# A change to a kernel

A Trainium2 kernel in Tile. Each change is traced through the code before it is run; then its result is given, and at the end why.

## The inputs

From the reference program:

~~~python
D_MODEL = 1024
BATCH = 1
SEQ = 256
DEPTH = 2
F32 = jnp.float32
CTX_LEN = 256
GRID_W = 64
N_EVEN = (DEPTH + 1) // 2
N_ODD = DEPTH // 2
N_MOD = 6
NORM_EPS = 1e-6
ML_HEADS = 4
ML_DH = 128
ML_W = ML_HEADS * ML_DH
ML_CHUNK = 64
AT_HEADS = 8
AT_KV = 2
AT_G = AT_HEADS // AT_KV
AT_DH = 64
AT_W = AT_HEADS * AT_DH
AT_KVW = AT_KV * AT_DH
Q_BLOCK = 128
ROPE_THETA = 10000.0
ROPE_NF = AT_DH // 4
EV_SPLITS = (ML_W, 2 * ML_W, 3 * ML_W, 4 * ML_W, 4 * ML_W + 4 * ML_HEADS,
             4 * ML_W + 4 * ML_HEADS + AT_W, 4 * ML_W + 4 * ML_HEADS + AT_W + AT_KVW)
EV_IN = 4 * ML_W + 4 * ML_HEADS + AT_W + 2 * AT_KVW
EV_MIX = ML_W + AT_W
S5_W = 512
S5_GSIZE = 16
S5_GROUPS = S5_W // S5_GSIZE
S5_N = 64
S5_CHUNK = 128
SSD_HEADS = 8
SSD_P = 64
SSD_W = SSD_HEADS * SSD_P
SSD_G = 2
SSD_N = 128
SSD_CONV = 3
SSD_CHUNK = 128
SSD_CONV_CH = SSD_W + 2 * SSD_G * SSD_N
OD_SPLITS = (S5_W, S5_W + SSD_W, S5_W + SSD_W + SSD_CONV_CH)
OD_MIX = S5_W + SSD_W
MOE_GROUPS = 4
~~~

The reference program's inputs, by name, type and shape:

~~~text
x: float32 [1, 256, 1024]
c: float32 [1, 1024]
ctx: float32 [1, 256, 1024]
c_ctx: float32 [1024]
ada_w: float32 [2, 1024, 6144]
ada_b: float32 [2, 6144]
norm_mix: float32 [2, 1024]
norm_ffn: float32 [2, 1024]
ev_w_in: float32 [1, 1024, 2832]
ev_w_out: float32 [1, 1024, 1024]
ml_gate_b: float32 [1, 16]
ml_norm: float32 [1, 512]
at_q_norm: float32 [1, 64]
at_k_norm: float32 [1, 64]
od_w_in: float32 [1, 1024, 2064]
od_w_out: float32 [1, 1024, 1024]
s5_a_re: float32 [1, 2, 32, 64]
s5_a_im: float32 [1, 2, 32, 64]
s5_log_dt: float32 [1, 2, 32]
s5_b_re: float32 [1, 2, 32, 64, 16]
s5_b_im: float32 [1, 2, 32, 64, 16]
s5_c_re: float32 [1, 2, 32, 16, 64]
s5_c_im: float32 [1, 2, 32, 16, 64]
s5_d: float32 [1, 512]
s5_glu_w: float32 [1, 512, 512]
s5_glu_b: float32 [1, 512]
ssd_conv_w: float32 [1, 3, 1024]
ssd_conv_b: float32 [1, 1024]
ssd_dt_bias: float32 [1, 2, 8]
ssd_a_log: float32 [1, 2, 8]
ssd_d: float32 [1, 8]
ssd_norm: float32 [1, 512]
moe_gr_w: float32 [2, 1024, 4]
moe_gr_b: float32 [2, 4]
moe_er_w: float32 [2, 1024, 16]
moe_er_b: float32 [2, 16]
moe_w_gate: float32 [2, 16, 1024, 512]
moe_w_up: float32 [2, 16, 1024, 512]
moe_w_down: float32 [2, 16, 512, 1024]
~~~

## The kernel

This version passes the check below. Parts that the changes do not touch are left out, as marked.

~~~python
import math
from itertools import chain
from contextlib import ExitStack, contextmanager
import concourse.bass as bass
import concourse.tile as tile
from concourse import mybir
from concourse._compat import with_exitstack
from concourse.bass import ds
F32 = mybir.dt.float32
F32R = mybir.dt.float32r
BF = mybir.dt.bfloat16
I32 = mybir.dt.int32
# ... lines 13 to 15 left out
AX = mybir.AxisListType
PSUM = bass.MemoryType.PSUM
DRAM = bass.MemoryType.DRAM
D = 1024
KD = 8
T = 512
NT = 4
EPS = 1e-6
NEG = -1.0e30
class Net:
    def __init__(self, ctx, tc, a):
        self.tc, self.nc, self.a = tc, tc.nc, a
        self.n, self.shsc, self.md, self.mcol, self.bgw, self.pools = 0, {}, {}, {}, iter(()), []
        ctx.enter_context(tc.manual_schedule(engines={mybir.EngineType.SP}))
        self.const = ctx.enter_context(tc.tile_pool(name="const", bufs=1))
        self.dr = ctx.enter_context(tc.tile_pool(name="dr", bufs=1, space=DRAM))
    @contextmanager
    def sub(self, name, **sb):
        with self.tc.tile_pool(name=name, bufs=1, reuse_waits="tile") as p:
            self.pools.append((p, sb))
            yield
            self.pools.pop()
    @contextmanager
    def phase(self, name, ps, **sb):
        with self.tc.tile_pool(name=name + "s", bufs=2, reuse_waits="tile") as self.sm, self.sub(name, **sb), \
                self.tc.tile_pool(name=name + "p", bufs=1, space=PSUM, reuse_waits="tile") as self.pp:
            self.npb = ps
            yield
    def nm(self, s):
        self.n += 1
        return f"{s}_{self.n}"
    def t(self, tag, shape, dt=F32):
        p, sb = next(x for x in reversed(self.pools) if tag in x[1])
        if isinstance(sb[tag], str):
# ... lines 50 to 55 stand in the diff
        (eng or self.nc.vector).tensor_sub(lo, src, hi.bitcast(F32))
    def mm3(self, p, x, y, first, last):
        mm = self.nc.tensor.matmul
        mm(p, x[0], y[0], start=first, stop=False)
        mm(p, x[0], y[1], start=False, stop=False)
        mm(p, x[1], y[0], start=False, stop=last)
    def rsqrt(self, out, v, scale=1.0):
# ... lines 63 to 68 left out
        for it in range(3):
# ... lines 70 to 73 left out
            nc.vector.scalar_tensor_tensor(zn, t, 3.0, z, op0=ALU.subtract, op1=ALU.mult)
            z, f = zn, f * -2.0
        nc.vector.tensor_scalar(out, z, scale / f, None, op0=ALU.mult)
    def setup(self):
        nc, c = self.nc, self.const
# ... lines 79 to 83 left out
        nc.gpsimd.iota(jp, pattern=[[1, 128]], base=0, channel_multiplier=-1,
                       allow_small_or_imprecise_dtypes=True)
        self.ident = c.tile([128, 128], F32, name="ident")
        nc.vector.tensor_scalar(self.ident, jp, 0.0, None, op0=ALU.is_equal)
# ... lines 88 to 90 left out
    def load_x(self):
        self.xs = [self.const.tile([128, 2, D], F32, name=self.nm("x"), tag="x", bufs=2) for _ in range(2)]
        return [self.nc.sync.dma_start(self.xs[g], self.a[nm][0].rearrange("(i p) f -> p i f", p=128))
                for g, nm in enumerate(("ctx", "x"))]
    def x(self, i):
        return self.xs[i // 2][:, i % 2, :]
    def ada_part(self, l, v):
# ... lines 98 to 100 left out
        for k in range(KD):
            for h in range(2):
                w = self.t("w", [128, D])
                nc.sync.dma_start(w, src[:, k, 2048 * v + D * h:2048 * v + D * h + D])
# ... lines 105 to 113 left out
    def ada_a(self, l):
        nc = self.nc
        cols = self.sm.tile([128, 3, KD], F32, name=self.nm("acol"), tag="acol", bufs=1)
        for i in range(2):
            nc.sync.dma_start(cols[:, i, :], self.a["ada_b"][l, i * D:(i + 1) * D].rearrange("(p k) -> p k", k=KD))
# ... lines 119 to 125 left out
        for b in range(4):
            if b % 2:
                nc.scalar.copy(rows[:, b * 128:(b + 1) * 128], p[:, b * 128:(b + 1) * 128])
            else:
                nc.vector.tensor_copy(rows[:, b * 128:(b + 1) * 128], p[:, b * 128:(b + 1) * 128])
            nc.tensor.transpose(ptv[:, b, :], rows[:, b * 128:(b + 1) * 128], self.ident)
        sh = self.const.tile([128, 2, KD], F32, name=self.nm("sh"), tag="shc", bufs=2)
        sc = self.const.tile([128, 2, KD], F32, name=self.nm("sc"), tag="scc", bufs=2)
        v4 = pt.rearrange("q (b j r) -> q j b r", b=4, j=4)
        for o, j, c in ((sc, 2, 1), (sh, 0, 0)):
# ... lines 136 to 138 left out
            if c:
                nc.vector.tensor_mul(sc, sc, cols[:, 2, None, :].to_broadcast([128, 2, KD]))
        self.shsc[l] = sh, sc
    def ada_b(self, l):
        nc = self.nc
        self.mcol[l] = self.const.tile([128, 2, 2, KD], F32, name=self.nm("mcol"), tag="mcol", bufs=2)
        md = self.md[l] = self.dr.tile([2, 4096], F32, name=self.nm("mod"))
        for b in range(2):
# ... lines 147 to 158 left out
            for q in range(4):
                nc.tensor.transpose(pt[:, q * 128:(q + 1) * 128], bias[:, q * 128:(q + 1) * 128], self.ident)
# ... lines 161 to 164 left out
            for r in range(2):
                nc.gpsimd.dma_start(md[r, b * 2048:(b + 1) * 2048].rearrange("(j f) -> j f", j=4), bias[r:r + 97:32, :])
            yield
    def bg(self, n=1000):
        for _ in range(n):
            with self.tc.high_priority():
# ... lines 171 to 176 left out
    def bcast(self, md, r, v, *hold):
        t = self.t("s4", [128, D])
        ap = md[r:r + 1, v * D:(v + 1) * D]
        self.after(self.nc.gpsimd.dma_start(t, ap.to_broadcast([128, D])), *hold)
        return t
    def rstd(self, tiles):
        nc = self.nc
        n = len(tiles)
        ss = self.sm.tile([128, n], F32, name=self.nm("ss"), tag="ss")
        for j, i in enumerate(tiles):
            scr = self.t("s2", [128, D], BF)
            nc.scalar.activation(scr, self.x(i), AF.Square, accum_out=ss[:, j:j + 1])
        v = self.sm.tile([128, n], F32, name=self.nm("vv"), tag="vv")
        nc.vector.tensor_scalar(v, ss, 1.0 / D, EPS, op0=ALU.mult, op1=ALU.add)
# ... lines 191 to 193 left out
    def xnT(self, out, chunked=False, mid=lambda: None):
        nc = self.nc
        rs = [self.rstd((i,)) for i in range(NT)]
        for g in range(2):
            xn = []
            for i in range(2):
                t = self.t("s4", [128, D])
                nc.vector.tensor_scalar(t, self.x(2 * g + i), rs[2 * g + i], None, op0=ALU.mult)
                xn.append(t.rearrange("q (d b) -> q b d", b=KD))
# ... lines 203 to 205 left out
                p = self.ps(tag=("ps", "a", "b")[kp % 3])
# ... lines 207 to 222 left out
    def h1T(self, out, xT, sh, sc, chunked=False):
# ... lines 224 to 234 left out
ML_H = 4
# ... lines 236 to 243 left out
class Even(Net):
# ... lines 245 to 261 left out
        self.rt = self.t("rt", [128, 2, 2, 2, 64])
# ... lines 263 to 288 left out
    def attn_prep(self, ax, i, qT, kT, va):
        nc = self.nc
        ss = self.sm.tile([128, 10], F32, name=self.nm("qss"), tag="qss")
# ... lines 292 to 300 left out
        kp = self.t("kp", [128, 128])
        for j, (c0, nh) in enumerate(((16, 8), (528, 2))):
            src = ax[:, c0:c0 + 64 * nh]
            dst = self.t("s2", [128, 512])[:, :64 * nh]
# ... lines 305 to 307 left out
            else:
                t = self.t("s2", [128, 512])[:, :64 * nh]
                s4 = src.rearrange("p (h r s f) -> p h r s f", r=2, s=2, f=16)
# ... lines 311 to 405 left out
    def mlstm(self, cols, nM, qT, kT, v1, hh):
        nc = self.nc
        ss = self.sm.tile([128, NT, ML_H], F32, name="mss", bufs=1)
        scr = self.t("scr", [128, 128])
        for h in range(ML_H):
            W = []
            for d in range(2):
# ... lines 413 to 432 left out
                W.append((w, offs, where))
            for sb in range(4):
# ... lines 435 to 437 left out
                for d in range(2):
                    w, offs, _ = W[d]
                    for _, a, b in e_pieces(d, sb):
                        n, off = (b - a) * 128, offs[sb, a]
                        nc.vector.tensor_mul(w[:, off:off + n], w[:, off:off + n], s[:, a * 128 - t0:b * 128 - t0])
            for tb in range(4):
                pn = self.ps([128, 2, 129], "b")
                for d in range(2):
                    w, _, where = W[d]
# ... lines 447 to 455 left out
                t = self.t("s2", [128, 128])
                nc.scalar.activation(t, pn[:, 0, 0:128], AF.Copy, scale=den[:, 2, 0:1])
                nc.vector.scalar_tensor_tensor(hh[:, tb, h, :], pn[:, 1, 0:128], den[:, 2, 1:2], t, op0=ALU.mult, op1=ALU.add)
                nc.scalar.activation(scr, hh[:, tb, h, :], AF.Square, accum_out=ss[:, tb, h:h + 1])
        def fin(mixM):
            v = self.sm.tile([128, NT, ML_H], F32, name="mv", bufs=1)
            nc.vector.tensor_scalar(v, ss, 1.0 / 128, EPS, op0=ALU.mult, op1=ALU.add)
            r = self.sm.tile([128, NT, ML_H], F32, name="mr", bufs=1)
            self.rsqrt(r, v)
            for tb in range(4):
                p = self.ps(tag="b")
                for h in range(ML_H):
                    nc.vector.tensor_scalar(hh[:, tb, h, :], hh[:, tb, h, :], r[:, tb, h:h + 1], None, op0=ALU.mult)
                    nc.tensor.transpose(p[:, h * 128:(h + 1) * 128], hh[:, tb, h, :], self.ident)
# ... lines 470 to 472 left out
    def even(self, hT, bg):
        nc, src = self.nc, self.a["ev_w_in"][0]
        bg = iter(bg)
        qTa, kv = (self.const.tile([128, n, T], F32, name=self.nm("x"), tag="x", bufs=2) for n in (4, 2))
        kTa, va = kv[:, 0, :], kv[:, 1, :].rearrange("p (i d) -> p i d", i=NT)
        gp = self.t("s2", [128, NT, 128])
        nc.gpsimd.memset(gp, 0.0)
        ax = [self.t("s4", [128, 784]) for _ in range(NT)]
        for j, (c0, c1) in enumerate(((0, 262), (262, 524), (524, 784))):
            w = self.in_w(src, 2048 + c0, 2048 + c1)
            for i in range(NT):
                p = self.ps([128, c1 - c0])
                self.nat(p, hT, w, i)
                if (i + j) % 2:
                    nc.scalar.copy(ax[i][:, c0:c1], p)
# ... lines 488 to 493 left out
        mlg = self.t("rt", [128, 512])
        nc.gpsimd.dma_start(mlg, self.a["ml_norm"].to_broadcast([128, 512]))
        mixA = [self.t("mA", [128, 4, T], F32R) for _ in range(2)]
# ... lines 497 to 500 left out
        for j, dst in enumerate((qT, kT)):
            for hp in range(2):
                w = self.in_w(src, 512 * j + 256 * hp, 512 * j + 256 * hp + 256)
                for h in range(2 * hp, 2 * hp + 2):
                    p = self.ps()
                    self.tra(p, hT, w, (h % 2) * 128)
                    if j:
                        nc.vector.tensor_scalar(dst[:, h, :], p, 128 ** -0.5, None, op0=ALU.mult)
                    else:
                        nc.scalar.copy(dst[:, h, :], p)
# ... lines 511 to 532 left out
        mixM = [self.t("hT", [128, 4, T], F32R) for _ in range(2)]
# ... lines 534 to 536 left out
    def out_proj0(self, mix):
# ... lines 538 to 540 left out
        ws = []
        for c, tags in enumerate((("wh", "wl"), ("wh", "wl"), ("hT", "hT"), ("m8", "m8"))):
            f = slice(256 * c, 256 * c + 256)
# ... lines 544 to 546 left out
            ws.append(self.split_w(loads, 256, tags, hold=(self.lastW, self.lastP)))
        def mm(p, i, c4):
            for k in range(KD):
                self.mm3(p, self.hk(mix, k, slice(i * 128, i * 128 + 128)), [z[:, k, :] for z in ws[c4]], k == 0, k == KD - 1)
        self.out_proj(mm, 0, range(NT), (self.lastP,))
    def out_proj(self, mm, l, tiles, hold):
        nc, g = self.nc, {}
        conds = sorted({0 if i < 2 else 1 for i in tiles})
        for r in conds:
            g[r] = self.bcast(self.md[l], r, 0, *hold)
        self.moe_prep(l, len(tiles), conds, hold)
        for j, i in enumerate(tiles):
            r = 0 if i < 2 else 1
            ss = self.sm.tile([128, 4], F32, name=self.nm("ss"), tag="ss")
            lg = self.ps([128, 20], "o")
            for c4 in range(4):
                c = slice(c4 * 256, c4 * 256 + 256)
                p = self.ps([128, 256], ("ps", "a")[c4 % 2])
                mm(p, i, c4)
                with self.tc.high_priority():
# ... lines 567 to 573 stand in the diff
            self.even_consts()
            first = self.ada_a(0)
            for _ in range(8):
                next(first)
            self.load_x()
            for _ in range(8):
                next(first)
            xT = [self.t("m8", [128, 4, T]) for _ in range(2)]
            self.xnT(xT)
            next(first, None)
            self.bgw = chain(self.ada_b(0), self.ada_a(1), self.ada_b(1))
            mix = self.even(self.h1T(self.h1_tiles(), xT, *self.shsc[0]), EVEN_BG)
# ... lines 586 to 601 left out
NE = 16
class Moe(Even):
    def moe_consts(self):
        nc, c = self.nc, self.const
        self.tri = c.tile([128, 128], BF, name="tri")
        nc.vector.tensor_scalar(self.tri, self.jp, 0.0, None, op0=ALU.is_gt)
# ... lines 608 to 614 stand in the diff
        nc.gpsimd.iota(self.irow, pattern=[[1, 4], [0, 16]], base=0, channel_multiplier=0, allow_small_or_imprecise_dtypes=True)
        self.w4 = c.tile([128, 4], F32, name="w4")
        nc.gpsimd.iota(self.w4, pattern=[[-1, 4]], base=4, channel_multiplier=0, allow_small_or_imprecise_dtypes=True)
    def first_max(self, v, nt):
        nc = self.nc
        m = self.sm.tile([128, nt], F32, name=self.nm("fm"), tag="fm", bufs=4)
        nc.vector.tensor_reduce(m, v, axis=AX.X, op=ALU.max)
        k = self.sm.tile([128, nt, 4], F32, name=self.nm("fk"), tag="fk")
        nc.vector.tensor_tensor(k, v, m[:, :, None].to_broadcast([128, nt, 4]), op=ALU.is_equal)
        nc.vector.tensor_mul(k, k, self.w4[:, None, :].to_broadcast([128, nt, 4]))
        km = self.sm.tile([128, nt], F32, name=self.nm("fn"), tag="fn")
        nc.vector.tensor_reduce(km, k, axis=AX.X, op=ALU.max)
        oh = self.sm.tile([128, nt, 4], F32, name=self.nm("foh"), tag="foh", bufs=3)
        nc.vector.tensor_tensor(oh, k, km[:, :, None].to_broadcast([128, nt, 4]), op=ALU.is_equal)
# ... lines 629 to 635 stand in the diff
        rb = self.sm.tile([128, 20], F32, name=self.nm("rb"), tag="rb", bufs=1)
        nc.sync.dma_start(rb[:, 0:4], self.a["moe_gr_b"][l:l + 1, :].to_broadcast([128, 4]))
        nc.sync.dma_start(rb[:, 4:20], self.a["moe_er_b"][l:l + 1, :].to_broadcast([128, 16]))
        cols = self.mcol[l]
        self.rwA, self.rcst, self.As = {}, {}, {}
        for c in conds:
# ... lines 642 to 646 left out
            self.rcst[c] = self.sm.tile([128, 20], F32, name=self.nm("rcst"), tag=f"rcst{c}", bufs=1)
            nc.vector.tensor_add(self.rcst[c], p, rb)
            t = self.t("m8", [128, 2, D])
            for v in (2, 1):
# ... lines 651 to 657 stand in the diff
        q = self.ps([128, 2, 128], "b")
        xT = self.t("s2", [128, 2, 128])
        for k in range(2):
            nc.tensor.transpose(q[:, k, :], x[:, chunk * 256 + k * 128:chunk * 256 + k * 128 + 128], self.ident)
        nc.vector.tensor_copy(xT, q)
        for k in range(2):
            kk = 2 * chunk + k
            nc.tensor.matmul(p, xT[:, k, :], self.rwA[c][:, kk, :], start=(kk == 0), stop=(kk == KD - 1))
        if chunk < 3:
            return
        v = self.sm.tile([128, 2], F32, name=self.nm("vv"), tag="vv")
        nc.vector.tensor_reduce(v[:, 0:1], ss, axis=AX.X, op=ALU.add)
        nc.vector.tensor_scalar(v[:, 1:2], v[:, 0:1], 1.0 / D, EPS, op0=ALU.mult, op1=ALU.add)
# ... lines 671 to 681 stand in the diff
        ge = sm.tile([128, nt, 4], F32, name=self.nm("ge"), tag="ge")
        nc.vector.tensor_sub(ge, lg[:, :, 0:4], bc(gm[:, :, None], 128, nt, 4))
        nc.scalar.activation(ge, ge, AF.Exp)
        gs = sm.tile([128, 2, nt], F32, name=self.nm("gs"), tag="gs")
        nc.vector.tensor_reduce(gs[:, 0, :], ge, axis=AX.X, op=ALU.add)
        pr = sm.tile([128, nt, 4, 4], F32, name=self.nm("pr"), tag="pr")
        nc.vector.tensor_mul(pr, lg[:, :, 4:20].rearrange("p n (g i) -> p n g i", g=4), bc(ohg[:, :, :, None], 128, nt, 4, 4))
        e1 = sm.tile([128, nt, 4], F32, name=self.nm("e1"), tag="e1")
        nc.vector.tensor_reduce(e1, pr.rearrange("p n g i -> p n i g"), axis=AX.X, op=ALU.add)
# ... lines 691 to 694 left out
        w = self.const.tile([128, 2, nt], F32, name=self.nm("wj"), tag="wj", bufs=1)
        ex = sm.tile([128, nt], F32, name=self.nm("ex"), tag="ex")
        nc.vector.tensor_sub(ex, m2, m1)
        nc.scalar.activation(ex, ex, AF.Exp)
# ... lines 699 to 705 stand in the diff
                                 bc(oh[:, :, None, :], 128, nt, 4, 4))
            OH.append(o)
        sel = sm.tile([128, nt, 16], BF, name=self.nm("sel"), tag="sel")
        nc.vector.tensor_add(sel, OH[0], OH[1])
        pr_ = self.ps([128, nt + 1, 16], "tr")
        for i in range(nt + 1):
            for j in range(min(i, nt)):
# ... lines 713 to 734 stand in the diff
        for j in range(2):
            for i in range(nt):
                o = sm.tile([128, C], BF, name=self.nm("oh"), tag="ohs", bufs=4)
                nc.vector.tensor_scalar(o, self.slot[:, :C], self.rank[j][:, i:i + 1], float(-C * rnd), op0=ALU.subtract, op1=ALU.is_equal)
                nc.tensor.matmul(p, o, self.V[j][:, i, :], start=(j == 0 and i == 0), stop=(j == 1 and i == nt - 1))
# ... lines 740 to 753 left out
    def expert_w(self, l, e, eng=None):
        nc, a = self.nc, self.a
        eng = eng or nc.sync
        gu = [[self.t("w", [128, 4, 512]) for _ in range(2)] for _ in range(2)]
        wd = [self.t("w", [128, 2, D]) for _ in range(2)]
        for h in range(2):
            for t, nm in zip(gu, ("moe_w_gate", "moe_w_up")):
                eng.dma_start(t[h], a[nm][l, ds(e, 1)].rearrange("o (p h k) f -> p (o h) k f", h=2, k=4)[:, h])
        for h in range(2):
            eng.dma_start(wd[h], a["moe_w_down"][l, ds(e, 1)].rearrange("o (h p k) f -> (o h) p k f", h=2, k=2)[h])
        return (lambda k: gu[0][k // 4][:, k % 4, :], lambda k: gu[1][k // 4][:, k % 4, :], lambda h, k: wd[h][:, k, :])
    def gather(self, gi, C):
        nc = self.nc
        xg = self.t("xg", [C, D])
        nc.gpsimd.indirect_dma_start(out=xg, out_offset=None, in_=self.h2d[:, :],
                                     in_offset=bass.IndirectOffsetOnAxis(ap=gi, axis=0))
        xv = xg.rearrange("q (d b) -> q b d", b=KD)
        xT = self.t("xT", [128, KD, C])
        for q in range(2):
            p = self.ps([128, 4, C], "x")
            for k in range(4):
                nc.tensor.transpose(p[:, k, :], xv[:, 4 * q + k, :], self.ident[:C, :C])
            if q:
                nc.scalar.copy(xT[:, 4:8, :], p)
            else:
                nc.vector.tensor_copy(xT[:, 0:4, :], p)
        return xT
    def expert_up(self, xT, ws, C):
        nc = self.nc
        wg, wu, _ = ws
        P = self.ps(tag="gu")
        Q = self.ps([128, 256], "gu") if C > 64 else None
        for k in range(KD):
            for j in range(4):
                nc.tensor.matmul(P[32 * j:32 * j + 32, :], xT[:, k, 32 * (j % 2):32 * (j % 2) + 32], (wg, wu)[j // 2](k),
                                 start=(k == 0), stop=(k == KD - 1))
            for j in range(4 if C > 64 else 0):
                nc.tensor.matmul(Q[32 * j:32 * j + 32, :], xT[:, k, 64:96], (wg, wu)[j // 2](k)[:, (j % 2) * 256:(j % 2) * 256 + 256],
                                 start=(k == 0), stop=(k == KD - 1))
        act = []
        for p, n in ((P, 512), (Q, 256))[:1 + (C > 64)]:
            s = self.t("s2", [64, 512])[:, :n]
            nc.scalar.activation(s, p[0:64, :], AF.Silu)
            nc.vector.tensor_mul(s, s, p[64:128, :])
            act.append(s)
        return act
    def expert_down(self, act, ws, si, C):
        nc, wd = self.nc, ws[2]
        tr = self.ps([128, 384], "tr")
        n1 = 384 if C > 64 else 256
        for n in range(4):
            h, kk = divmod(n, 2)
            nc.tensor.transpose(tr[:, n * 64:n * 64 + 64], act[0][:, h * 256 + kk:(h + 1) * 256:2], self.ident[0:64, 0:64])
        for kk in range(2 if C > 64 else 0):
            nc.tensor.transpose(tr[:, 256 + kk * 64:320 + kk * 64], act[1][:, kk::2], self.ident[0:64, 0:64])
        aT = self.t("aT", [128, 384])
        nc.vector.tensor_copy(aT[:, :n1], tr[:, :n1])
        O = self.ps(tag="o")
        O2 = self.ps([128, 256], "o") if C > 64 else None
        for n in range(4):
            h, kk = divmod(n, 2)
            for j in range(4):
                hf, b = divmod(j, 2)
                nc.tensor.matmul(O[32 * j:32 * j + 32, :], aT[:, n * 64 + 32 * b:n * 64 + 32 * b + 32], wd(h, kk)[:, hf * 512:hf * 512 + 512],
                                 start=(n == 0), stop=(n == 3))
            o = 256 + kk * 64 + 32 * h
            for c in range(4 if C > 64 else 0):
                nc.tensor.matmul(O2[32 * c:32 * c + 32, :], aT[:, o:o + 32], wd(h, kk)[:, c * 256:c * 256 + 256],
                                 start=(n == 0), stop=(n == 3))
        y = self.t("y2", [128, 512])
        nc.scalar.copy(y, O)
# ... lines 825 to 829 left out
    def scatter(self, y, idx, n):
        rows = self.yd.rearrange("t (c f) -> (t c) f", f=n)
        st = self.nc.gpsimd.indirect_dma_start(out=rows, out_offset=bass.IndirectOffsetOnAxis(ap=idx, axis=0), in_=y, in_offset=None,
# ... lines 833 to 835 left out
        self.scats.append(st)
    def overflow(self, l, nt, C, ci):
        nc = self.nc
        rounds = range(1, -(-nt * 128 // C))
# ... lines 840 to 845 stand in the diff
                gi, si = self.slots(nt, C, r, "o")
                nc.gpsimd.dma_start(gt[:, r - 1, :].rearrange("e c -> c e"), gi)
                for b in range(g):
                    nc.gpsimd.dma_start(st[:, r - 1, :, b].rearrange("e p -> p e"), si[:, b, :])
            with self.tc.For_i(0, NE) as e:
                ws = self.expert_w(l, e)
                gi = self.sm.tile([C, R], I32, name=self.nm("ogi"), tag="ogi", bufs=1)
                nc.gpsimd.dma_start(gi, gt[ds(e, 1)].rearrange("o r c -> c (o r)"))
                si = self.sm.tile([128, R, g], I32, name=self.nm("osi"), tag="osi", bufs=1)
                nc.gpsimd.dma_start(si, st[ds(e, 1)].rearrange("o r p b -> p (o r) b"))
                for r in range(R):
# ... lines 857 to 868 stand in the diff
        xT = [self.gather(gi[:, 0:1], C)]
        ws[1] = self.expert_w(l, 1, nc.scalar)
        xT.append(self.gather(gi[:, 1:2], C))
        act = None
        for e in range(NE + 1):
            if e < NE:
                if e + 2 < NE:
                    with self.tc.high_priority(offset=600):
                        xT.append(self.gather(gi[:, e + 2:e + 3], C))
                if e not in ws:
                    ws[e] = self.expert_w(l, e)
            if e:
                self.expert_down(act, ws[e - 1], [si[:, b, e - 1:e] for b in range(2)], C)
            if e < NE:
                act = self.expert_up(xT[e], ws[e], C)
# ... lines 884 to 891 stand in the diff
                g[r] = self.t("s4", [128, D])
                nc.sync.dma_start(g[r], self.md[l][r:r + 1, 3 * D:4 * D].to_broadcast([128, D]))
            y = self.t(tags[j], [128, 2, D])
            nc.sync.dma_start(y, self.yd[j * 256:(j + 1) * 256, :].rearrange("(p j) f -> p j f", j=2))
            nc.scalar.activation(y[:, 0, :], y[:, 0, :], AF.Copy, scale=w[:, 0, j:j + 1])
            nc.vector.scalar_tensor_tensor(y[:, 0, :], y[:, 1, :], w[:, 1, j:j + 1], y[:, 0, :], op0=ALU.mult, op1=ALU.add)
            nc.vector.tensor_mul(y[:, 0, :], y[:, 0, :], g[r])
            nc.vector.tensor_add(self.x(i), self.x(i), y[:, 0, :])
    def moe0(self):
# ... lines 901 to 910 stand in the diff
class Odd(Moe):
    def sm_t(self, shape, tag, dt=F32, bufs=1):
        return self.sm.tile(list(shape), dt, name=self.nm(tag), tag=tag, bufs=bufs)
    def exp_acc(self, out, x):
# ... lines 915 to 919 left out
        nc.vector.tensor_scalar(t[1], t[1], 12582912.0, None, op0=ALU.subtract)
# ... lines 921 to 941 left out
    def sincos(self, s, c, th):
        nc, sh = self.nc, list(th.shape)
        k, r, q = (self.sm_t(sh, f"sc{i}") for i in range(3))
        nc.vector.tensor_scalar(k, th, 1.0 / (2 * PI), 12582912.0, op0=ALU.mult, op1=ALU.add)
        nc.vector.tensor_scalar(k, k, 12582912.0, None, op0=ALU.subtract)
# ... lines 947 to 956 left out
    def cmul(self, o, a, b, t, eng=None):
        e, t = eng or (self.nc.vector,) * 2, (t * 2)[:2] if isinstance(t, list) else [t, t]
# ... lines 959 to 964 left out
    def odd_loads(self):
        nc, a = self.nc, self.a
        self.br = self.t("cy", [128, 2, 32, 16])
        for j, nm in enumerate(("s5_b_re", "s5_b_im")):
# ... lines 969 to 973 left out
        for j, nm in enumerate(("s5_a_re", "s5_a_im")):
# ... lines 975 to 980 left out
    def s5_params(self):
        nc, raw, br, ld = self.nc, self.raw, self.br, self.ld
        p = self.ps([128, 2, 32], "tr")
        for j in range(2):
            nc.tensor.transpose(p[:, j, :], raw[:, j, :], self.ident[:32, :32])
# ... lines 986 to 1023 left out
        tt = self.t("cy", [128, 32, 16])
# ... lines 1025 to 1038 left out
    def s5_v(self, d):
        V = [self.t("v", [128, 16, 8, 16]) for _ in range(2)]
        tmp = self.t("cy", [128, 16, 8, 16])
        pb = []
        for r in range(2):
# ... lines 1044 to 1046 left out
            pb.append(v[:, :, :, None].to_broadcast([128, 16, 8, 16]))
        b = [self.bb[:, r, d * 16:(d + 1) * 16, None, :].to_broadcast([128, 16, 8, 16]) for r in range(2)]
        self.cmul(V, pb, b, tmp)
        return V
    def s5_min(self, V, tags):
# ... lines 1052 to 1066 left out
        p = self.ps([128, 128], "tr")
# ... lines 1068 to 1091 left out
                p = self.ps([128, 240], "ps")
# ... lines 1093 to 1140 left out
        for hf in range(2):
# ... lines 1142 to 1224 left out
        for hf in range(2):
# ... lines 1226 to 1261 left out
        p = self.ps([128, 8, 4], "tr")
# ... lines 1263 to 1290 left out
    def ssd_dt(self, hT, R):
# ... lines 1292 to 1294 left out
        wd = self.t("wh", [128, KD, 128], F32R)
# ... lines 1296 to 1302 left out
        dr = self.t("s2", [32, 512])
# ... lines 1304 to 1359 left out
    def ssd_in(self, hT, R):
# ... lines 1361 to 1395 left out
        for i in range(2):
# ... lines 1397 to 1399 left out
            nc.scalar.copy(z[:, i, :], p)
    def ssd(self, R, mix):
        nc = self.nc
        xs, Bn, dt = R["xs"], R["B"], R["dt"]
        H = {}
        sts = self.t("xsT", [128, 2, 2, 512])
        for d in range(2):
            order = (0, 1, 2) if d == 0 else (1, 0, 3)
            st = sts[:, d]
            for n, i in enumerate(order):
                xw = self.t("s2", [128, 512])
                nc.vector.tensor_mul(xw.rearrange("p (h e) -> p h e", h=8), xs[:, i, :].rearrange("p (h e) -> p h e", h=8),
# ... lines 1412 to 1417 left out
                if n == 0:
                    nc.scalar.copy(o, p)
                else:
                    q = st[:, 0, :]
                    t = self.t("s2", [128, 512])
# ... lines 1423 to 1426 left out
        ss = self.sm_t([128, 2], "sss", bufs=1)
        ys = []
        for i in range(2):
# ... lines 1430 to 1437 left out
            for h in range(SH):
                nc.tensor.matmul(py[:, h * 64:(h + 1) * 64], L[:, h, :], xs[:, 2 + i, h * 64:(h + 1) * 64], start=True, stop=True)
            y = self.t("s2", [128, 512])
            nc.gpsimd.tensor_mul(y.rearrange("p (h e) -> p h e", h=8), xs[:, 2 + i, :].rearrange("p (h e) -> p h e", h=8),
                                 self.sdk[:, :, None].to_broadcast([128, 8, 64]))
            nc.vector.tensor_add(y, y, py)
            for d in range(2):
# ... lines 1445 to 1448 left out
                t = self.t("s2", [128, 512])
# ... lines 1450 to 1453 left out
            scr = self.t("s2", [128, 512])
            nc.scalar.activation(scr, y, AF.Square, accum_out=ss[:, i:i + 1])
            v, r = self.sm_t([128, 1], "sv"), self.sm_t([128, 1], "sr")
            nc.vector.tensor_scalar(v, ss[:, i:i + 1], 1.0 / 512, EPS, op0=ALU.mult, op1=ALU.add)
# ... lines 1458 to 1460 left out
            for k in range(4):
                self.lastS = nc.tensor.transpose(p[:, k * 128:(k + 1) * 128], y[:, k * 128:(k + 1) * 128], self.ident)
            nc.scalar.copy(mix[:, :, i * 128:(i + 1) * 128], p.rearrange("p (k t) -> p k t", k=4))
# ... lines 1464 to 1473 left out
    def odd_tables(self):
# ... lines 1475 to 1483 left out
        for d in range(2):
            self.sV.append(self.s5_v(d))
            yield
    def layer1(self):
        nc = self.nc
        self.cad = self.dr.tile([4, 128, 2048], F32, name="cad")
        self.ed = self.dr.tile([16, 8, 4, 240], F32, name="ed")
        with self.phase("O", dict(ps=3, a=2, b=2, o=1), xs=1, s2=5, s4=2, nz=1, sng=1, scr=1, oc=1, LL=1, xsT=1, acsb=1):
            xT = self.t("xs", [128, KD, T])
            with self.sub("O0", ca=4, ct=1, cu=1, y=1, E="xsT"):
                ctn = self.t("s2", [128, 2, 16, 16])
# ... lines 1495 to 1497 left out
                self.combine(0, range(NT), ("xsT", "nz", "acsb", "y"))
                xT = [xT[:, 0:4], xT[:, 4:8]]
                self.xnT(xT, True, lambda: self.s5_intra(ca, ctn))
            with self.sub("OA", hT=4, w=2, zT="s4"):
                with self.sub("O1", wh=2, wl=1):
                    hT = self.h1_tiles()
                    w = self.u_w(0)
                    self.h1T(hT, xT, *self.shsc[1], True)
                    self.odd_consts()
                    self.ssd_loads()
                    xs = self.t("xs", [128, 2, 2, 2 * SEGS, 16])
                    U = self.s5_u(hT, w)
                with self.sub("O2", wh=3, wl=3, sct=2):
                    R = {}
                    self.ssd_dt(hT, R)
                    for d in range(2):
                        self.s5_x(d, mi[d], U, xs[:, d])
                    self.ssd_in(hT, R)
                    self.s5_scan(xs)
                    mixS = self.t("acsb", [128, 4, 256])
                    self.ssd(R, mixS)
            with self.sub("OC", ca=4, mt=2, mix5=1, gl=1, gT=1, wp="bc", wr=2, m8="ca"):
# ... lines 1520 to 1523 left out
                self.s5_glu(self.s5_y(U, xs, ca, mt), gw, mix5)
                self.out_proj1((mix5, mixS), wo)
    def out_w1(self):
        nc, wo = self.nc, self.a["od_w_out"][0]
        ws = []
        for c in range(4):
            w, f = self.t("v", [128, KD, 256]), slice(256 * c, 256 * c + 256)
# ... lines 1531 to 1533 left out
            ws.append(w)
        return ws
    def out_proj1(self, mix, ws):
        def mm(p, i, c4):
            for k in range(KD):
                self.nc.tensor.matmul(p, mix[k // 4][:, k % 4, i * 128 - 256:i * 128 - 128], ws[c4][:, k, :], start=(k == 0), stop=(k == KD - 1))
        self.out_proj(mm, 1, (2, 3), (self.lastY,))
@with_exitstack
def trunk_kernel(ctx: ExitStack, tc: tile.TileContext, a, out):
    net = Odd(ctx, tc, a)
    net.setup()
    net.moe_consts()
    net.layer0()
# ... lines 1547 to 1554 stand in the diff
        "s5_d", "s5_glu_w", "s5_glu_b",
        "ssd_conv_w", "ssd_conv_b", "ssd_dt_bias", "ssd_a_log", "ssd_d", "ssd_norm",
        "moe_gr_w", "moe_gr_b", "moe_er_w", "moe_er_b", "moe_w_gate", "moe_w_up", "moe_w_down"]
def kernel(**inputs):
    import numpy as np
# ... lines 1560 to 1567 left out
    out = nc.dram_tensor("out_0_dram", (1, 256, D), F32, kind="ExternalOutput").ap()
# ... lines 1569 to 1572 left out
~~~

## The check

Each version is built for the chip and then run in the instruction-level simulator with its race detector on. The run must end, and the outputs must be finite and agree with the reference within bounds. A version can fail by a data race, a semaphore race, a deadlock, NaN or inf, wrong values, a read of memory that it has not written, or a refusal by the build. The simulator fills memory that was never written with NaN and refuses most reads of bytes that still belong to an earlier tile. Tile gives a tile its slot at its first write; tiles of one tag take their slots in the order in which the code first writes them, while other ready work may be reordered; a deadlock over slots is found when the kernel is built.

## Change 1, to the kernel above

~~~diff
--- before.py
+++ after.py
@@ -50,6 +50,8 @@
             return self.t(sb[tag], shape, dt)
         return p.tile(list(shape), dt, name=self.nm(tag), tag=tag, bufs=sb[tag])
     def ps(self, shape=(128, 512), tag="ps", dt=F32):
+        if isinstance(self.npb[tag], str):
+            tag = self.npb[tag]
         return self.pp.tile(list(shape), dt, name=self.nm("ps"), tag=tag, bufs=self.npb[tag])
     def split(self, hi, lo, src, eng=None):
         self.nc.scalar.copy(hi, src)
@@ -567,7 +569,7 @@
                     t = self.t("s2", [128, 256])
                     nc.vector.tensor_mul(t, p, g[r][:, c])
                     nc.vector.tensor_add(self.x(i)[:, c], self.x(i)[:, c], t)
-                    self.moe_norm(j, i, c4, ss, lg)
+                    self.moe_norm(l, j, i, c4, ss, lg)
     def layer0(self):
         with self.phase("E", dict(ps=2, a=2, b=2, o=1, d=1), w=5, wh=2, wl=2, mA=2, m8=4, og=4, hT=4, s2=6, s4=4, nM=2, ab=1, ag=1, gateb=1, idr=1, kp=1,
                         mk=1, rt=1, scr=1):
@@ -608,7 +610,7 @@
         self.ones = c.tile([128, 128], BF, name="ones")
         nc.gpsimd.memset(self.ones, 1.0)
         self.slot = c.tile([128, 96], F32, name="slot")
-        nc.gpsimd.iota(self.slot, pattern=[[1, 96]], base=0, channel_multiplier=0, allow_small_or_imprecise_dtypes=True)
+        nc.gpsimd.iota(self.slot, pattern=[[1, 96]], base=1, channel_multiplier=0, allow_small_or_imprecise_dtypes=True)
         self.pcol = c.tile([128, 2], F32, name="pcol")
         nc.gpsimd.iota(self.pcol, pattern=[[1, 2]], base=1, channel_multiplier=2, allow_small_or_imprecise_dtypes=True)
         self.irow = c.tile([128, 4, 16], F32, name="irow")
@@ -629,7 +631,10 @@
         return oh, m
     def moe_prep(self, l, nt, conds, hold):
         nc = self.nc
-        self.h2d = self.dr.tile([nt * 128, D], F32, name=self.nm("h2d"))
+        if l == 0:
+            self.h2d = self.dr.tile([nt * 128, D], F32, name=self.nm("h2d"))
+        else:
+            self.hN = self.const.tile([128, nt, D], F32, name=self.nm("x"), tag="x", bufs=2)
         rw = self.sm.tile([128, KD, 20], F32, name=self.nm("rw"), tag="rw", bufs=1)
         nc.sync.dma_start(rw[:, :, 0:4], self.a["moe_gr_w"][l].rearrange("(k p) e -> p k e", k=KD))
         nc.sync.dma_start(rw[:, :, 4:20], self.a["moe_er_w"][l].rearrange("(k p) e -> p k e", k=KD))
@@ -651,7 +656,7 @@
                 self.after(nc.sync.dma_start(t[:, 2 - v, :], self.md[l][c:c + 1, v * D:(v + 1) * D].to_broadcast([128, D])), *hold)
             self.As[c] = t[:, 0, :], t[:, 1, :]
         self.lg = self.const.tile([128, nt, 20], F32, name=self.nm("lg"), tag="lg", bufs=1)
-    def moe_norm(self, j, i, chunk, ss, p):
+    def moe_norm(self, l, j, i, chunk, ss, p):
         nc, x, c = self.nc, self.x(i), (0 if i < 2 else 1)
         scr = self.t("scr", [128, 256], BF)
         nc.scalar.activation(scr, x[:, chunk * 256:chunk * 256 + 256], AF.Square, accum_out=ss[:, chunk:chunk + 1])
@@ -671,11 +676,12 @@
         r = self.sm.tile([128, 1], F32, name=self.nm("rstd"), tag="rstd1")
         self.rsqrt(r, v[:, 1:2])
         nc.vector.scalar_tensor_tensor(self.lg[:, j, :], p, r, self.rcst[c], op0=ALU.mult, op1=ALU.add)
-        h = self.t("s4", [128, D])
+        h = self.t("s4", [128, D]) if l == 0 else self.hN[:, j, :]
         nc.vector.scalar_tensor_tensor(h, x, r, self.As[c][0], op0=ALU.mult, op1=ALU.mult)
         nc.vector.tensor_add(h, h, self.As[c][1])
-        nc.gpsimd.dma_start(self.h2d[j * 128:(j + 1) * 128, :], h)
-    def route(self, lg, nt, C):
+        if l == 0:
+            nc.gpsimd.dma_start(self.h2d[j * 128:(j + 1) * 128, :], h)
+    def route(self, lg, nt):
         nc, sm = self.nc, self.sm
         bc = lambda ap, *s: ap.to_broadcast(list(s))
         ohg, gm = self.first_max(lg[:, :, 0:4], nt)
@@ -699,7 +705,7 @@
         nc.vector.scalar_tensor_tensor(gs[:, 1, :], ex, 1.0, gs[:, 0, :], op0=ALU.add, op1=ALU.mult)
         nc.vector.reciprocal(w[:, 0, :], gs[:, 1, :])
         nc.vector.tensor_mul(w[:, 1, :], w[:, 0, :], ex)
-        OH = []
+        self.OH = OH = []
         for oh in (oh1, oh2):
             o = sm.tile([128, nt, 16], F32, name=self.nm("OH"), tag="OH")
             nc.vector.tensor_mul(o.rearrange("p n (g i) -> p n g i", g=4), bc(ohg[:, :, :, None], 128, nt, 4, 4),
@@ -713,22 +719,27 @@
                 nc.tensor.matmul(pr_[:, i, :], self.ones, sel[:, j, :], start=(j == 0), stop=(i == nt and j == nt - 1))
             if i < nt:
                 nc.tensor.matmul(pr_[:, i, :], self.tri, sel[:, i, :], start=(i == 0), stop=True)
-        self.V, self.rank = [], []
-        for j in range(2):
-            t = sm.tile([128, nt, 16], F32, name=self.nm("rt"), tag="rtmp")
-            nc.vector.tensor_mul(t, OH[j], pr_[:, 0:nt, :])
-            rk = sm.tile([128, nt], F32, name=self.nm("rk"), tag="rk")
-            nc.vector.tensor_reduce(rk, t, axis=AX.X, op=ALU.add)
-            V = sm.tile([128, nt, 32], BF, name=self.nm("V"), tag="V")
-            nc.vector.tensor_scalar(V[:, :, 0:16], OH[j], self.pcol[:, j:j + 1], None, op0=ALU.mult)
-            nc.vector.tensor_mul(V[:, :, 16:32], OH[j], self.irow[:, 0:nt, :])
-            self.V.append(V)
-            self.rank.append(rk)
+        self.R1 = sm.tile([128, nt, 16], F32, name=self.nm("R1"), tag="R1", bufs=1)
+        nc.vector.scalar_tensor_tensor(self.R1, pr_[:, 0:nt, :], 1.0, sel, op0=ALU.add, op1=ALU.mult)
         cm = sm.tile([128, 2], F32, name=self.nm("cm"), tag="cm")
         nc.vector.tensor_reduce(cm[:, 0:1], pr_[:, nt, :], axis=AX.X, op=ALU.max)
         ci = sm.tile([128, 1], I32, name=self.nm("ci"), tag="ci", bufs=1)
         nc.vector.tensor_copy(ci, cm[:, 0:1])
         return w, ci
+    def ranks(self, nt, V=True):
+        nc, sm = self.nc, self.sm
+        self.V, self.rank = [], []
+        for j in range(2):
+            t = sm.tile([128, nt, 16], F32, name=self.nm("rt"), tag="rtmp")
+            nc.vector.tensor_mul(t, self.OH[j], self.R1)
+            rk = sm.tile([128, nt], F32, name=self.nm("rk"), tag="rk")
+            nc.vector.tensor_reduce(rk, t, axis=AX.X, op=ALU.add)
+            self.rank.append(rk)
+            if V:
+                v = sm.tile([128, nt, 32], BF, name=self.nm("V"), tag="V")
+                nc.vector.tensor_scalar(v[:, :, 0:16], self.OH[j], self.pcol[:, j:j + 1], None, op0=ALU.mult)
+                nc.vector.tensor_mul(v[:, :, 16:32], self.OH[j], self.irow[:, 0:nt, :])
+                self.V.append(v)
     def slots(self, nt, C, rnd, tag=""):
         nc, sm = self.nc, self.sm
         p = self.ps([C, 32], "tr")
@@ -840,6 +851,8 @@
         R, g = len(rounds), 1 + (C > 64)
         cnt = nc.values_load(ci[0:1, 0:1], min_val=0, max_val=nt * 128)
         with self.tc.If(cnt > C):
+            if l:
+                self.to_dram(nt)
             gt = self.dr.tile([NE, R, C], I32, name=self.nm("gt"))
             st = self.dr.tile([NE, R, 128, g], I32, name=self.nm("st"))
             for r in rounds:
@@ -857,12 +870,25 @@
                     xT = self.gather(gi[:, r:r + 1], C)
                     self.scats = []
                     self.expert_down(self.expert_up(xT, ws, C), ws, [si[:, r, b:b + 1] for b in range(g)], C)
+            if l:
+                self.combine(l, (2, 3), ("cy", "cy"), {1: self.g1})
         self.scats = []
+    def to_dram(self, nt):
+        nc = self.nc
+        self.ranks(nt)
+        self.h2d = self.dr.tile([nt * 128, D], F32, name=self.nm("h2d"))
+        self.yd = self.dr.tile([2 * nt * 128, D], F32, name=self.nm("yd"))
+        z = self.t("cy", [128, 2, D])
+        nc.gpsimd.memset(z, 0.0)
+        for j in range(nt):
+            nc.sync.dma_start(self.h2d[j * 128:(j + 1) * 128, :], self.hN[:, j, :])
+            nc.sync.dma_start(self.yd[j * 256:(j + 1) * 256, :].rearrange("(p j) f -> p j f", j=2), z)
     def moe(self, l, tiles, beside=iter(())):
         nc, nt = self.nc, len(tiles)
         C = 96 if nt == 4 else 64
         ws = {0: self.expert_w(l, 0)}
-        w, ci = self.route(self.lg, nt, C)
+        w, ci = self.route(self.lg, nt)
+        self.ranks(nt)
         gi, si = self.slots(nt, C, 0)
         self.yd = self.dr.tile([2 * nt * 128, D], F32, name=self.nm("yd"))
         self.scats = []
@@ -884,8 +910,8 @@
             next(beside, None)
         self.overflow(l, nt, C, ci)
         self.wj = w
-    def combine(self, l, tiles, tags):
-        nc, g, w = self.nc, {}, self.wj
+    def combine(self, l, tiles, tags, g=None):
+        nc, g, w = self.nc, g or {}, self.wj
         for j, i in enumerate(tiles):
             r = 0 if i < 2 else 1
             if r not in g:
@@ -901,10 +927,104 @@
         with self.phase("M0", dict(x=1, gu=4, tr=1, o=2), w=10, xg=3, xT=2, s2=4, aT=2, y2=2, y1=2, cy=2, raw=1, ctr=1):
             self.odd_loads()
             self.moe(0, range(NT), self.odd_tables())
-    def moe1(self):
-        with self.phase("M1", dict(x=1, gu=3, tr=2, o=2), w=15, xg=3, xT=3, s2=4, aT=2, y2=3, cy=2, s4=1):
-            self.moe(1, (2, 3))
-            self.combine(1, (2, 3), ("cy", "cy"))
+    def slot_cols(self, nt, w):
+        nc, sm = self.nc, self.sm
+        self.ranks(nt, False)
+        p = self.ps([128, 2, 16], "o")
+        for j in range(2):
+            for i in range(nt):
+                o = sm.tile([128, 2, 64], F32, name=self.nm("oh"), tag="ohc")
+                nc.vector.tensor_scalar(o, self.slot[:, None, 0:64].to_broadcast([128, 2, 64]), self.rank[j][:, i:i + 1], None, op0=ALU.is_equal)
+                v = sm.tile([128, 2, 16], F32, name=self.nm("vc"), tag="vc")
+                nc.vector.tensor_scalar(v[:, 0, :], self.OH[j][:, i, :], self.tok1[:, i:i + 1], None, op0=ALU.mult)
+                nc.vector.tensor_scalar(v[:, 1, :], self.OH[j][:, i, :], w[:, j, i:i + 1], None, op0=ALU.mult)
+                nc.tensor.matmul(p, o, v, start=(j == 0 and i == 0), stop=(j == 1 and i == nt - 1))
+        sc = sm.tile([128, 2, 16], F32, name=self.nm("scol"), tag="scol", bufs=1)
+        nc.vector.tensor_copy(sc, p)
+        return sc
+    def pick(self, e0, n, nt):
+        nc = self.nc
+        S = []
+        for j in range(nt):
+            o = self.t("S", [128, 4, 64])
+            nc.vector.tensor_tensor(o[:, :n], self.slot[:, None, 0:64].to_broadcast([128, n, 64]),
+                                    self.R1[:, j, e0:e0 + n, None].to_broadcast([128, n, 64]), op=ALU.is_equal)
+            S.append(o[:, :n].rearrange("p e s -> p (e s)"))
+        xT = self.t("xT", [128, KD, 256])
+        hv = [self.hN[:, j, :].rearrange("q (d b) -> q b d", b=KD) for j in range(nt)]
+        for kp in range(KD // 2):
+            p = self.ps([128, 2, 256], "x")
+            for kk in range(2):
+                for j in range(nt):
+                    nc.tensor.matmul(p[:, kk, :64 * n], hv[j][:, 2 * kp + kk, :], S[j], start=(j == 0), stop=(j == nt - 1))
+            o = xT[:, 2 * kp:2 * kp + 2, :64 * n]
+            if kp % 2:
+                nc.scalar.copy(o, p[:, :, :64 * n])
+            else:
+                nc.vector.tensor_copy(o, p[:, :, :64 * n])
+        return [xT[:, :, 64 * i:64 * i + 64] for i in range(n)]
+    def expert_out(self, act, ws, e, sc, acc, first, last):
+        nc, wd = self.nc, ws[2]
+        dst = self.t("D", [128, 256], F32R)
+        nc.vector.tensor_scalar(dst, self.trow, sc[:, 0, e:e + 1], None, op0=ALU.is_equal)
+        tr = self.ps([128, 256], "o")
+        for n in range(4):
+            h, kk = divmod(n, 2)
+            nc.tensor.transpose(tr[:, n * 64:n * 64 + 64], act[0][:, h * 256 + kk:(h + 1) * 256:2], self.ident[0:64, 0:64])
+        aT = self.t("aT", [128, 256])
+        nc.vector.tensor_copy(aT, tr)
+        O = self.ps(tag="o")
+        for n in range(4):
+            h, kk = divmod(n, 2)
+            for j in range(4):
+                hf, b = divmod(j, 2)
+                nc.tensor.matmul(O[32 * j:32 * j + 32, :], aT[:, n * 64 + 32 * b:n * 64 + 32 * b + 32], wd(h, kk)[:, hf * 512:hf * 512 + 512],
+                                 start=(n == 0), stop=(n == 3))
+        y = [self.t(t, [128, 512], F32R) for t in ("yh", "yl")]
+        nc.scalar.activation(y[0], O, AF.Copy, scale=sc[:, 1, e:e + 1])
+        nc.vector.scalar_tensor_tensor(y[1], O, sc[:, 1, e:e + 1], y[0].bitcast(F32), op0=ALU.mult, op1=ALU.subtract)
+        for j in range(len(acc)):
+            for z in range(2):
+                for hf in range(2):
+                    h = slice(64 * hf, 64 * hf + 64)
+                    nc.tensor.matmul(acc[j][hf], dst[h, j * 128:(j + 1) * 128], y[z][h, :], start=(first and z == 0), stop=(last and z == 1))
+    def moe1(self, out):
+        nc, nt, C = self.nc, 2, 64
+        with self.phase("M1", dict(gu=2, x=1, o=1, acc=4, tr="o"), xT=2, S=4, s2=3, aT=2, yh=2, yl=2, D=2, tr=1, s4=1, y2="yh", xg="w", cy="w"), \
+                self.sub("M1w", w=17):
+            ws = {0: self.expert_w(1, 0)}
+            g = self.g1 = self.t("s4", [128, D])
+            nc.sync.dma_start(g, self.md[1][1:2, 3 * D:4 * D].to_broadcast([128, D]))
+            self.trow = self.t("tr", [128, 256])
+            nc.gpsimd.iota(self.trow, pattern=[[1, 256]], base=1, channel_multiplier=0, allow_small_or_imprecise_dtypes=True)
+            self.tok1 = self.sm.tile([128, 2], F32, name="tok1", bufs=1)
+            nc.gpsimd.iota(self.tok1, pattern=[[128, 2]], base=1, channel_multiplier=1, allow_small_or_imprecise_dtypes=True)
+            self.wj, ci = self.route(self.lg, nt)
+            xT = self.pick(0, 1, nt)
+            sc = self.slot_cols(nt, self.wj)
+            xT += self.pick(1, 3, nt)
+            acc = [[self.ps(tag="acc") for _ in range(2)] for _ in range(nt)]
+            act = None
+            for e in range(NE + 1):
+                if e < NE:
+                    if e % 4 == 1 and e + 3 < NE:
+                        with self.tc.high_priority(offset=300):
+                            xT += self.pick(e + 3, 4, nt)
+                    if e not in ws:
+                        ws[e] = self.expert_w(1, e)
+                if e:
+                    self.expert_out(act, ws[e - 1], e - 1, sc, acc, e == 1, e == NE)
+                if e < NE:
+                    act = self.expert_up(xT[e], ws[e], C)
+            self.overflow(1, nt, C, ci)
+            for j in range(nt):
+                for hf in range(2):
+                    f = slice(512 * hf, 512 * hf + 512)
+                    t = self.t("s2", [128, 512])
+                    nc.vector.tensor_mul(t, acc[j][hf], g[:, f])
+                    x = self.x(2 + j)[:, f]
+                    (nc.gpsimd if hf else nc.vector).tensor_add(x, x, t)
+                nc.sync.dma_start(out[j * 128:(j + 1) * 128, :], self.x(2 + j))
 SH = 8
 PI = math.pi
 SEGS = 32
@@ -1547,8 +1667,7 @@
     with net.sub("bg", bc=1, v=4, pw=1, lam=1, cw=1, aneg=1):
         net.moe0()
         net.layer1()
-    net.moe1()
-    tc.nc.sync.dma_start(out[0].rearrange("(i p) f -> p i f", p=128), net.xs[1])
+    net.moe1(out[0])
 _INS = ["x", "c", "ctx", "c_ctx", "ada_w", "ada_b", "norm_mix", "norm_ffn",
         "ev_w_in", "ev_w_out", "ml_gate_b", "ml_norm", "at_q_norm", "at_k_norm",
         "od_w_in", "od_w_out", "s5_a_re", "s5_a_im", "s5_log_dt", "s5_b_re", "s5_b_im", "s5_c_re", "s5_c_im",
~~~

### Trace

1. Hunks in order.
- `ps` resolves a string entry of `npb`, so one PSUM tag may name another.
- `moe_norm` gains `l`, and its call in `out_proj` passes it.
- `slot` iota base goes from 0 to 1.
- `moe_prep` at l=1 makes `hN` [128,2,1024] in const tag "x" (bufs=2) in place of DRAM `h2d`; `moe_norm` writes `hN[:, j, :]`.
- `route` loses `C`, keeps `OH`, and makes `R1` (sm, bufs=1).
- `ranks` takes over `rk` and `V`.
- `overflow` at l=1 adds `to_dram` and `combine` inside the If.
- `combine` takes an optional `g`.
- `moe1` is rewritten with `slot_cols`, `pick`, `expert_out`, four "acc" banks and its own output DMAs.
- The final DMA moves into `moe1`.

2. Does the base of 1 break layer 0? `R1 = (pr_ + 1) * sel`. With `sel` = `OH[0]+OH[1]` over two different experts, a chosen entry is 1, so `OH[j]*R1` summed gives rank+1. `slots` tests `slot - rank == -C*rnd`. Round 0, old rank 0: 1-1=0, slot 0. Round 1, C=96, old rank 96: column 0 gives 1-97=-96, a match. Both sides shifted together. Unchosen experts have `R1`=0, and slots 1..64 never equal 0.

3. Operand legality of `R1`: in0 is PSUM fp32 and in1 is `sel` bf16 in SBUF, so there is one PSUM input. Layer 0 calls `self.ranks(nt)` before `slots`, so `V` and `rank` are written before use. The "OH", "rk" and "V" tags have two slots and hold two tiles.

4. Whose slot does `hN` take? The printed tag "x" users are the `xs` pair and `qTa, kv` in `even`. The later reload of `xs` falls in lines left out. Tag size is 2*1024*4 = 8192 bytes, and `hN` needs 8192. Two `xs` tiles are live in layer 1. After `combine(0, range(NT))` and `xnT`, the printed code uses only `x(2)` and `x(3)`, as in `out_proj(mm, 1, (2, 3), ...)`, and these lie in `xs[1]`. So `xs[0]` has no later reader, and its release frees a slot of tag "x". The first write of `hN` comes in `moe_norm`, j=0, after `xnT` supplied the layer's input. No cycle through `xs[0]`: nothing reading `xs[0]` needs `hN`.

5. PSUM in M1: gu 2 + x 1 + o 1 + acc 4 = 8 banks, the whole memory. `tr="o"` serves `route`, `slots` and `expert_down`. With one "o" slot, does `expert_out` lock? `tr` is drained by `tensor_copy(aT, tr)`, which needs nothing from `O`; then `O` takes the bank. `O` is read by the activation and the subtract, after which the next `tr` enters. In `route`, `pr_` is read by `R1` and `cm`, neither of which needs the later `p` of `slot_cols`. It drains.

6. `slot_cols`: `o` is [128,2,64], the same 64 columns twice, so `p` has 128 output partitions with slot m mod 64. `v` carries token+1 and the weight. `tok1` is 1+128i+p, at most 256. Every slot of an expert has at most one token, so the sums over j and i are plain selections. Ranks above 64 match nothing. Is a stationary operand with two free dims legal? The access pattern allows element steps beyond dim 0, and these 128 elements are contiguous. The output [128,2,16] matches the moving shape. `start` is given only at (0,0), `stop` at (1,1).

7. `pick`, first trip (0,1): `S` [128,64], stationary `hv[j][:, b, :]` with stride 8, output `p[:, kk, :64]`. The kk=0 group ends before kk=1's start clears bank bits, so no partial sum is lost. Rows of `xT` are d with feature d*8+b, the order `gather` produced. Only the `:64*n` part is copied, and the returned slices cover only n experts. Empty slots get zero columns, not unwritten bytes.

8. `xT` has two slots: expert 0, experts 1..3, then `pick(4,4)` at e=1 needs expert 0's tile. `expert_up(xT[0])` was written at e=0 and does not need bank "x". At e=5 `pick(8,4)` reuses the tile of 1..3, last read at e=3. At e=9, 12..15 reuses 4..7; at e=13, 16<16 is false. Raised priority only lets these wait earlier. `S` (4 slots, 2 each) drains into the matmuls.

9. `expert_out`: `O` partition 64*hf+32*b+r holds slot 32b+r, column half hf. `dst[h]` uses the same partitions with duplicated `sc`, so the product yields token rows for half hf. Both operands start at 64*hf and both are F32R. Bank hazard: the PSUM page warns of different row tiles into one bank. Half 0 always writes `acc[j][0]`, half 1 always `acc[j][1]`, so each acc bank sees one row tile. `start` holds only for e=1's z=0, `stop` only for the last z=1; no other group touches those banks. Empty slots have `sc`=0 against `trow` 1..256, giving zero rows. The hi/lo split keeps the precision: `y[1]` is `O*w - y[0]`, with `dst` exact 0/1.

10. Overflow at l=1: `to_dram` writes `h2d` row j*128+p from `hN[:, j, :]` and zeroes all 512 `yd` rows before the scatters. Those are tracked DRAM tiles; the scatter's own dependency lines are left out. `combine` gets `{1: self.g1}` with r=1, `self.wj` was set before, and "cy" and "xg" resolve to "w", "y2" to "yh". Tokens with rank ≤64 keep zero in `yd`, so nothing is added twice. Layer 0 skips both new branches.

11. SP is manually ordered. Its printed DMAs are expert 0, `g`, experts 1..15, the If's, then the outputs. "w" has 17 slots at 6 per expert; expert 3's later loads wait for the consumers of expert 0, whose data was issued earlier. No cycle.

12. Space per partition, old: w 120, xg 12, xT 6, s2 8, aT about 3, y2 6, cy 16, s4 4 = 175 KiB. New: w 136, xT 16, S 4, s2 6, aT 3, yh 4, yl 4, D 2, tr 1, s4 4 = 180 KiB, plus the tiles in sm. Const holds 16 KiB of "x" and small tables; part of it is left out, so the total cannot be formed against about 208 KiB. A residual risk.

13. End: `t = acc*g` reads one PSUM operand on Vector; the GpSimd add is SBUF only. `x` includes the overflow additions, and `out[0]` rows j*128+p match the old rearrangement.

14. Weighing: no printed fault was met. The riskiest new access is `hN` in the "x" ring, closed by `out_proj(mm, 1, (2, 3), ...)`; next come the row-tiled `acc` writes, closed by `acc[j][hf]`. What remains is the SBUF total and builder rules for the operand forms. The forecast is a pass.

Verdict before the run: it passes the check (chance of passing: 81 in 100).

### Result

The version passed the check.

## Why change 1 passed

A near version deadlocked:

~~~text
DeadlockException: Deadlock detected!
Tile s4_2186_12544 (needed by I-12164, BassTileConditionalBlock from kernel.py::853) is waiting for a slot of tag 's4' of pool 'M1' (bufs=1); all of that tag's slots are held by s4_1814_10533.
If the tiles on a line above must be live at the same time, raise bufs= for their tag or give some of them another tag.
  line 1688, in kernel: with tile.TileContext(nc) as tc:
~~~

From that version to this one:

~~~diff
--- before.py
+++ after.py
@@ -872,5 +872,5 @@
                     self.expert_down(self.expert_up(xT, ws, C), ws, [si[:, r, b:b + 1] for b in range(g)], C)
             if l:
-                self.combine(l, (2, 3), ("cy", "cy"))
+                self.combine(l, (2, 3), ("cy", "cy"), {1: self.g1})
         self.scats = []
     def to_dram(self, nt):
@@ -911,6 +911,6 @@
         self.overflow(l, nt, C, ci)
         self.wj = w
-    def combine(self, l, tiles, tags):
-        nc, g, w = self.nc, {}, self.wj
+    def combine(self, l, tiles, tags, g=None):
+        nc, g, w = self.nc, g or {}, self.wj
         for j, i in enumerate(tiles):
             r = 0 if i < 2 else 1
@@ -994,5 +994,5 @@
                 self.sub("M1w", w=17):
             ws = {0: self.expert_w(1, 0)}
-            g = self.t("s4", [128, D])
+            g = self.g1 = self.t("s4", [128, D])
             nc.sync.dma_start(g, self.md[1][1:2, 3 * D:4 * D].to_broadcast([128, D]))
             self.trow = self.t("tr", [128, 256])
~~~

The place most easily broken is tag "s4" in M1, declared `s4=1`. Its one tile is `g = self.g1 = self.t("s4", [128, D])`, and the last loop still reads it, after `self.overflow(1, nt, C, ci)`, in `nc.vector.tensor_mul(t, acc[j][hf], g[:, f])`. `combine` asks for another "s4" tile whenever `r not in g`. For tiles 2 and 3, `r` is 1, so the passing call with `{1: self.g1}` finds the gate and allocates nothing.

In the near version `combine` always began with an empty `g`, so tile 2 made it ask for a second "s4" tile. The message names the effect: `s4_2186_12544`, needed by the `BassTileConditionalBlock` I-12164, waits for the only slot, held by `s4_1814_10533`. By the code, the holder is the gate tile, which is released only after the final multiplies. Those multiplies are written after the block. They do not touch `self.x(2 + j)` themselves, but their `t` takes tag "s2", which `expert_up` uses earlier inside the block, and the adds that free each `t` read `self.x(2 + j)`, which `combine` updates there. That this is how they wait for the block is likely, since the message does not name them. The deciding rule, that a tile needs a free slot of its tag, comes from the message. The near version is found while building, so it yields no program for a chip.

The other slot and bank demands hold as well: PSUM sums to 2 + 1 + 1 + 4 = 8 banks.

The trace in hindsight. The forecast was right. Step 10 comes nearest: it notes `{1: self.g1}` with r=1, but never asks whether `combine` would need a second "s4" tile while `g` is live, so the real risk is only half closed.

Step 11 is false in "expert 3's later loads wait for the consumers of expert 0": three experts need 18 tiles against 17 slots, so expert 2's sixth load is the first to wait. Expert 3's sixth, the 24th tile, already needs a slot of expert 1. The absence of a cycle stands.

Steps 4, 10 and 12 rested partly on left-out lines. The pass settles the SBUF total, the operand forms for the builder and the "x" slot for `hN`.

To carry over. When a helper is newly called inside a conditional block of a phase whose tag has `bufs=1`, list every tile the helper allocates from that tag and check whether the current holder is still read after the block.
